# Input normalisation and transpose in `xprep`, the shift-state outputs, and the Tile scheduling mode

A Trainium2 kernel in Tile, reviewed for correctness before it was run.

## The reference

~~~python
import math
import jax, jax.numpy as jnp
from jax import lax
import numpy as np
D_MODEL = 1024
BATCH = 1
SEQ = 2048
DEPTH = 1
DEC_BATCH = 8
DEC_SEQ = 8
PAST_LEN = 16384
PAGE_SIZE = 128
MIX_W = D_MODEL
CONV_W = MIX_W // 2
RWKV_W = MIX_W - CONV_W
HEAD_DIM = 64
N_HEADS_RWKV = RWKV_W // HEAD_DIM
N_CONV_GROUPS = CONV_W // HEAD_DIM
CONV_K = 3
DECAY_LORA = 64
A_LORA = 64
CONV_COLS = 4 * CONV_W
RWKV_COLS = 4 * RWKV_W + DECAY_LORA + A_LORA
IN_COLS = CONV_COLS + RWKV_COLS
RMS_EPS = 1e-6
GN_EPS = 64e-5
DECAY_SCALE = math.exp(-0.5)
kernel_name = "hybrid_shortconv_rwkv7_decode_step"
def rms_norm(x, g):
    xf = x.astype(jnp.float32)
    y = xf * lax.rsqrt(jnp.mean(xf * xf, axis=-1, keepdims=True) + RMS_EPS)
    return (y * g.astype(jnp.float32)).astype(x.dtype)
def wkv7_scan(r, w, k, v, kk, a, s0):
    def step(S, inp):
        r_t, w_t, k_t, v_t, kk_t, a_t = inp
        sa = jnp.einsum('bhij,bhj->bhi', S, -kk_t)
        S = (S * w_t[:, :, None, :] + sa[..., :, None] * (kk_t * a_t)[..., None, :]
             + v_t[..., :, None] * k_t[..., None, :])
        o = jnp.einsum('bhij,bhj->bhi', S, r_t)
        return S, o
    xs = tuple(jnp.swapaxes(t, 0, 1) for t in (r, w, k, v, kk, a))
    s_fin, o = lax.scan(step, s0, xs)
    return jnp.swapaxes(o, 0, 1), s_fin
def mixer_layer(x, conv_buf, shift_prev, wkv0, norm_g, w_in, mu_shift, conv_w, w_dec2, w0,
                w_a2, a0, k_k, k_a, r_k, lnx_g, lnx_b, w_out):
    bsz, T, _ = x.shape
    xn = rms_norm(x, norm_g)
    p = xn @ w_in
    pc, pr = p[..., :CONV_COLS], p[..., CONV_COLS:]
    h = pc[..., 0:CONV_W]
    bg = pc[..., CONV_W:2 * CONV_W]
    cg = pc[..., 2 * CONV_W:3 * CONV_W]
    gc = pc[..., 3 * CONV_W:]
    u = cg * h
    u_ext = jnp.concatenate([conv_buf.astype(u.dtype), u], axis=1)
    z = (conv_w[0] * u_ext[:, 0:T] + conv_w[1] * u_ext[:, 1:T + 1]
         + conv_w[2] * u_ext[:, 2:T + 2])
    y_conv = bg * z * jax.nn.silu(gc)
    new_conv = u_ext[:, -(CONV_K - 1):]
    pr_first = shift_prev.astype(xn.dtype) @ w_in[:, CONV_COLS:]
    pr_prev = jnp.concatenate([pr_first[:, None], pr[:, :-1]], axis=1)
    pr = pr + mu_shift * (pr_prev - pr)
    new_shift = xn[:, -1]
    o0 = 3 * RWKV_W
    r = pr[..., 0:RWKV_W]
    k = pr[..., RWKV_W:2 * RWKV_W]
    v = pr[..., 2 * RWKV_W:o0]
    wl = pr[..., o0:o0 + DECAY_LORA]
    al = pr[..., o0 + DECAY_LORA:o0 + DECAY_LORA + A_LORA]
    gr = pr[..., o0 + DECAY_LORA + A_LORA:]
    f32 = jnp.float32
    decay = jnp.exp(-DECAY_SCALE * jax.nn.sigmoid((w0 + jnp.tanh(wl) @ w_dec2).astype(f32)))
    a = jax.nn.sigmoid((a0 + al @ w_a2).astype(f32))
    hs = (bsz, T, N_HEADS_RWKV, HEAD_DIM)
    rf = r.astype(f32).reshape(hs)
    kf = k.astype(f32)
    vf = v.astype(f32).reshape(hs)
    kk = (kf * k_k.astype(f32)).reshape(hs)
    kk = kk / jnp.maximum(jnp.sqrt(jnp.sum(kk * kk, axis=-1, keepdims=True)), 1e-12)
    kf = (kf * (1.0 + (a - 1.0) * k_a.astype(f32))).reshape(hs)
    af = a.reshape(hs)
    wf = decay.reshape(hs)
    o, s_fin = wkv7_scan(rf, wf, kf, vf, kk, af, wkv0.astype(f32))
    mean = jnp.mean(o, axis=-1, keepdims=True)
    var = jnp.mean(jnp.square(o - mean), axis=-1, keepdims=True)
    on = ((o - mean) * lax.rsqrt(var + GN_EPS)).reshape(bsz, T, RWKV_W)
    on = on * lnx_g.astype(f32) + lnx_b.astype(f32)
    bonus = jnp.sum(rf * kf * r_k.astype(f32), axis=-1, keepdims=True) * vf
    y_rwkv = (on + bonus.reshape(bsz, T, RWKV_W)).astype(x.dtype) * jax.nn.silu(gr)
    y = jnp.concatenate([y_conv, y_rwkv], axis=-1) @ w_out
    return x + y, new_conv, new_shift, s_fin.astype(wkv0.dtype)
def setup_inputs(seed: int = 0) -> dict:
    key = jax.random.key(seed)
    ks = jax.random.split(key, 24)
    f = jnp.float32
    nrm = lambda i, shape, s: jax.random.normal(ks[i], shape, f) * s
    return {
        "x_prompt": nrm(0, (BATCH, SEQ, D_MODEL), 1.0),
        "x_sample": nrm(1, (DEC_BATCH, DEC_SEQ, D_MODEL), 1.0),
        "state_conv": nrm(2, (DEPTH, DEC_BATCH, CONV_K - 1, CONV_W), 1.0),
        "state_shift": nrm(3, (DEPTH, DEC_BATCH, D_MODEL), 1.0),
        "state_wkv": nrm(4, (DEPTH, DEC_BATCH, N_HEADS_RWKV, HEAD_DIM, HEAD_DIM), 0.5),
        "norm_g": 1.0 + nrm(5, (DEPTH, D_MODEL), 0.02),
        "w_in": nrm(6, (DEPTH, D_MODEL, IN_COLS), D_MODEL ** -0.5),
        "mu_shift": jax.random.uniform(ks[7], (DEPTH, RWKV_COLS), f, 0.0, 1.0),
        "conv_w": nrm(8, (DEPTH, CONV_K, CONV_W), CONV_K ** -0.5),
        "w_dec2": nrm(9, (DEPTH, DECAY_LORA, RWKV_W), 0.1),
        "w0": nrm(10, (DEPTH, RWKV_W), 0.5) + 1.0,
        "w_a2": nrm(11, (DEPTH, A_LORA, RWKV_W), 0.1),
        "a0": nrm(12, (DEPTH, RWKV_W), 0.1),
        "k_k": 0.85 + nrm(13, (DEPTH, RWKV_W), 0.05),
        "k_a": 1.0 + nrm(14, (DEPTH, RWKV_W), 0.05),
        "r_k": nrm(15, (DEPTH, N_HEADS_RWKV, HEAD_DIM), 0.1),
        "lnx_g": 1.0 + nrm(16, (DEPTH, RWKV_W), 0.02),
        "lnx_b": nrm(17, (DEPTH, RWKV_W), 0.02),
        "w_out": nrm(18, (DEPTH, MIX_W, D_MODEL), MIX_W ** -0.5),
        "final_norm_g": 1.0 + nrm(19, (D_MODEL,), 0.02),
    }
def reference(x_prompt, x_sample, state_conv, state_shift, state_wkv, norm_g, w_in, mu_shift,
              conv_w, w_dec2, w0, w_a2, a0, k_k, k_a, r_k, lnx_g, lnx_b, w_out, final_norm_g):
    dt = x_prompt.dtype
    hp, hs = x_prompt, x_sample
    conv_p, shift_p, wkv_p, conv_s, shift_s, wkv_s = [], [], [], [], [], []
    for l in range(DEPTH):
        params = (norm_g[l], w_in[l], mu_shift[l], conv_w[l], w_dec2[l], w0[l], w_a2[l], a0[l],
                  k_k[l], k_a[l], r_k[l], lnx_g[l], lnx_b[l], w_out[l])
        hp, cp, sp, wp = mixer_layer(
            hp, jnp.zeros((BATCH, CONV_K - 1, CONV_W), dt), jnp.zeros((BATCH, D_MODEL), dt),
            jnp.zeros((BATCH, N_HEADS_RWKV, HEAD_DIM, HEAD_DIM), state_wkv.dtype), *params)
        hs, cs, ss, ws = mixer_layer(hs, state_conv[l], state_shift[l], state_wkv[l], *params)
        conv_p.append(cp); shift_p.append(sp); wkv_p.append(wp)
        conv_s.append(cs); shift_s.append(ss); wkv_s.append(ws)
    y_prompt = rms_norm(hp, final_norm_g)
    y_sample = rms_norm(hs, final_norm_g)
    return (y_prompt, y_sample, jnp.stack(conv_p), jnp.stack(shift_p), jnp.stack(wkv_p),
            jnp.stack(conv_s), jnp.stack(shift_s), jnp.stack(wkv_s))
_first_inputs = setup_inputs
def setup_inputs(seed=0):
    import zlib
    import numpy as np
    out = dict(_first_inputs(seed))
    spreads = {}
    factors = {}
    for name, (base, spread) in spreads.items():
        noise = np.random.default_rng([zlib.crc32(name.encode()), seed]).standard_normal(out[name].shape)
        drawn = base * np.exp(spread * noise) if base else spread * noise
        out[name] = __import__('jax').numpy.asarray(drawn.astype(out[name].dtype))
    for name, factor in factors.items():
        out[name] = (out[name] * factor).astype(out[name].dtype)
    return out
_narrow_inputs = setup_inputs
def setup_inputs(seed=0):
    out = dict(_narrow_inputs(seed))
    wider = {'k_k': 6.25, 'lnx_g': 10.43, 'lnx_b': 11.02, 'final_norm_g': 3.19}
    for name, times in wider.items():
        mean = out[name].mean()
        out[name] = (mean + times * (out[name] - mean)).astype(out[name].dtype)
    return out
_drawn_inputs = setup_inputs
def setup_inputs(seed=0):
    import zlib
    import numpy as np
    out = dict(_drawn_inputs(seed))
    spreads = {}
    factors = {}
    for name, (base, spread) in spreads.items():
        noise = np.random.default_rng([zlib.crc32(name.encode()), seed]).standard_normal(out[name].shape)
        drawn = base * np.exp(spread * noise) if base else spread * noise
        out[name] = __import__('jax').numpy.asarray(drawn.astype(out[name].dtype))
    for name, factor in factors.items():
        out[name] = (out[name] * factor).astype(out[name].dtype)
    return out
~~~

## The kernel before

This version passed the check below.

Parts that the change does not touch are left out, as marked.

~~~python
import math
from contextlib import ExitStack
import concourse.bass as bass
import concourse.tile as tile
from concourse import mybir
from concourse._compat import with_exitstack
F32 = mybir.dt.float32
F32R = mybir.dt.float32r
BF16 = mybir.dt.bfloat16
I32 = mybir.dt.int32
AF = mybir.ActivationFunctionType
ALU = mybir.AluOpType
PSUM = bass.MemoryType.PSUM
DRAM = bass.MemoryType.DRAM
D = 1024
CW = 512
HD = 64
KT = D // 128
SEQ = 2048
NB, NS = 8, 8
SAMP = NB * NS
NPAIR = 4
CH = 64
HALF = SEQ // 2
CONV_COLS = 4 * CW
DS = math.exp(-0.5)
RMS_EPS = 1e-6
GN_EPS = 64e-5
MAGIC = float(0x5F3759DF)
TW = 386
C_ID, C_BONES, C_HSEL = 0, 128, 256
NCONST = 258
C_MASK, C_SMASK, C_SCM, C_SCS, C_BM = 0, 128, 256, 640, 704
NMASK = 712
P_MU, P_KK, P_KA, P_RK, P_LG, P_LB, P_W0, P_A0, P_CW = 0, 17, 21, 25, 29, 33, 37, 41, 45
NPRM = 57
def constants():
    import numpy as np
    c = np.zeros((128, NCONST), np.float32)
    m = np.zeros((128, NMASK), np.float32)
    p = np.arange(128)
    s = p % 64
    t = np.arange(64)
    c[:, C_ID:C_ID + 128] = p[:, None] == p[None, :]
    strict = (s[:, None] < t[None, :])
    incl = (s[:, None] <= t[None, :])
    same = (s[:, None] // 8 == t[None, :] // 8)
    m[:, C_MASK:C_MASK + 64] = strict
    m[:, C_MASK + 64:C_MASK + 128] = incl
    m[:, C_SMASK:C_SMASK + 64] = strict & same
    m[:, C_SMASK + 64:C_SMASK + 128] = incl & same
    c[:, C_BONES:C_BONES + 128] = (p[:, None] // 64) == (p[None, :] // 64)
    c[:, C_HSEL] = p < 64
    c[:, C_HSEL + 1] = p >= 64
    m[:, C_SCM:C_SCM + 384] = (np.arange(384) % 64 != 0)[None, :]
    m[:, C_SCS:C_SCS + 64] = (t % 8 != 0)[None, :]
    m[:, C_BM:C_BM + 8] = (s[:, None] // 8) == np.arange(8)[None, :]
    return c, m
class Blk:
    def __init__(self, i, cols, c0, np_, p0, samp, base):
        self.i, self.cols, self.c0, self.np, self.p0, self.samp = i, cols, c0, np_, p0, samp
        self.o = base + p0
        self.t0 = 0 if samp else self.o
        self.nt = np_ + (SAMP if samp else 0)
        self.ch0 = p0 // CH
        self.nch = np_ // CH
def half_blocks(hf):
    if hf == 0:
        return [Blk(0, 330, 74, 256, 0, True, SAMP), Blk(1, 384, 0, 384, 256, False, SAMP),
                Blk(2, 384, 0, 384, 640, False, SAMP)]
    return [Blk(0, 256, 0, 256, 0, False, 0), Blk(1, 384, 0, 384, 256, False, 0),
            Blk(2, 384, 0, 384, 640, False, 0)]
@with_exitstack
def trunk_kernel(ctx, tc, I, O):
    nc = tc.nc
    act, dve, pe, pool, sync = nc.scalar, nc.vector, nc.tensor, nc.gpsimd, nc.sync
    pools = {}
    for nm in ("const", "xn", "w", "half", "pair", "tmp", "small", "ch"):
        pools[nm] = ctx.enter_context(tc.tile_pool(name=nm, bufs=1))
    psum = ctx.enter_context(tc.tile_pool(name="psum", bufs=1, space=PSUM))
    dram = ctx.enter_context(tc.tile_pool(name="dram", bufs=1, space=DRAM))
    cnt = [0]
    def T(pool, shape, tag, bufs=1, dt=F32):
        cnt[0] += 1
        return pools[pool].tile(shape, dt, tag=tag, bufs=bufs, name=f"{tag}_{cnt[0]}")
    def PS(shape, tag, bufs):
        cnt[0] += 1
        return psum.tile(shape, F32, tag=tag, bufs=bufs, name=f"{tag}_{cnt[0]}")
    def AX(shape):
        return PS(shape, "ax", 2)
    def CX(shape):
        return PS(shape, "cx", 1)
    def tmp():
        return T("tmp", [128, TW], "t", 7)
    def copy(out, in_, scale=1.0, bias=0.0):
        act.activation(out=out, in_=in_, func=AF.Copy, scale=scale, bias=bias)
    def stt(out, in0, scalar, in1, op0=ALU.mult, op1=ALU.mult, eng=dve):
        eng.scalar_tensor_tensor(out=out, in0=in0, scalar=scalar, in1=in1, op0=op0, op1=op1)
    def tt(out, in0, in1, op):
        dve.tensor_tensor(out=out, in0=in0, in1=in1, op=op)
    def mul(out, in0, in1):
        tt(out, in0, in1, ALU.mult)
    def mm(out, lhsT, rhs, start=True, stop=True):
        pe.matmul(out, lhsT=lhsT, rhs=rhs, start=start, stop=stop)
    yd = [[dram.tile([D, bl.nt], F32, name=f"yd{hf}{bl.i}") for bl in half_blocks(hf)] for hf in range(2)]
    cst = T("const", [128, NCONST], "cst")
    warm = T("small", [128, 1], "ss", 2)
    pool.memset(warm, 0.0)
    act.activation(out=warm, in_=warm, func=AF.Square)
    ident = cst[:, C_ID:C_ID + 128]
    bones = cst[:, C_BONES:C_BONES + 128]
    hsel = cst[:, C_HSEL:C_HSEL + 2]
    msk = T("const", [128, NMASK], "msk", 1, BF16)
    bmask = msk[:, C_BM:C_BM + 8]
    def rowtile():
        return T("half", [128, HALF + SAMP], "la0", 1)[:, :D]
    prm = T("const", [128, NPRM], "prm")
    stc = T("const", [128, 4, 16], "stc")
    def load_params():
        act.dma_start(out=cst[:, 128:], in_=I["consts"][:, 128:])
        act.dma_start(out=prm, in_=I["params"])
        act.dma_start(out=stc, in_=I["state_conv"])
    def load_masks():
        for q in range(2):
            m = slice(q * NMASK // 2, (q + 1) * NMASK // 2)
            t = tmp()[:, :NMASK // 2]
            act.dma_start(out=t, in_=I["masks"][:, m])
            pool.tensor_copy(out=msk[:, m], in_=t)
    def pcol(base, i):
        return prm[:, base + i:base + i + 1]
    omm = T("const", [128, 17], "omm")
    nkk = T("const", [128, 4], "nkk")
    hwa = T("const", [128, 8], "hwa")
    hka = T("const", [128, 4], "hka")
    c0 = T("const", [128, 4], "c0")
    carry = T("const", [128, 17], "carry")
    ucarry = T("const", [128, 4, 2], "ucarry")
    pool.memset(ucarry, 0.0)
    def derive():
        dve.tensor_scalar(out=omm, in0=prm[:, P_MU:P_MU + 17], scalar1=-1.0, scalar2=1.0, op0=ALU.mult, op1=ALU.add)
        dve.tensor_scalar(out=nkk, in0=prm[:, P_KK:P_KK + 4], scalar1=-1.0, scalar2=None, op0=ALU.mult)
        dve.tensor_scalar(out=hwa, in0=prm[:, P_W0:P_W0 + 8], scalar1=0.5, scalar2=None, op0=ALU.mult)
        dve.tensor_scalar(out=hka, in0=prm[:, P_KA:P_KA + 4], scalar1=0.5, scalar2=None, op0=ALU.mult)
        dve.tensor_scalar(out=c0, in0=hka, scalar1=-1.0, scalar2=1.0, op0=ALU.mult, op1=ALU.add)
    sst = []
    for p in range(NPAIR):
        t = T("const", [128, 64], f"sst{p}")
        pool.memset(t, 0.0)
        sst.append(t)
    def rsqrt(x, n, rows=128, tag="x"):
        w = {"g": 6, "n": 3, "x": 1}[tag]
        nb = 2
        y = T("small", [128, w], "nwy" + tag, nb)[:rows, :n]
        a = T("small", [128, w], "nwa" + tag, nb)[:rows, :n]
        dve.tensor_scalar(out=a.bitcast(I32), in0=x.bitcast(I32), scalar1=1, scalar2=None,
                          op0=ALU.logical_shift_right)
        dve.tensor_scalar(out=y.bitcast(I32), in0=a.bitcast(I32), scalar1=-1.0, scalar2=MAGIC,
                          op0=ALU.mult, op1=ALU.add)
        for _ in range(3):
            mul(a, y, y)
            stt(a, a, -0.5, x)
            stt(y, a, 1.5, y, ALU.add, ALU.mult)
        return y
    def split(hi, lo, src, eng=dve):
        copy(hi, src)
        eng.tensor_tensor(out=lo, in0=src, in1=hi.bitcast(F32), op=ALU.subtract)
    WR = T("w", [128, KT, 128], "wr", 1)
    def xprep(hf):
        grow = rowtile()
        if hf == 1:
            act.dma_start(out=grow, in_=I["norm_g"].partition_broadcast(128).rearrange("p a d -> p (a d)"))
        if hf == 0:
            act.dma_start(out=cst[:, 0:128], in_=I["consts"][:, 0:128])
        xh, xl = [], []
        stage = [0]
        def staging():
            stage[0] += 1
            if stage[0] == (5, 3)[hf] or stage[0] == 11:
                return T("half", [128, HALF + SAMP], "la1", 1)[:, :D]
            if stage[0] == 5:
                return WR.rearrange("p k c -> p (k c)")
            if stage[0] == 6 and hf == 0:
                return T("pair", [128, 32, 32], "na", 1).rearrange("p a b -> p (a b)")
            return T("half", [128, 1108], "hp", 4)[:, :D]
        for bl in half_blocks(hf):
            h = T("xn", [128, KT, bl.cols], f"xh{bl.i}", 1, F32R)
            l = T("xn", [128, KT, bl.cols], f"xl{bl.i}", 1, F32R)
            xh.append(h)
            xl.append(l)
            rows = []
            if bl.samp:
                rows.append((I["x_sample"], SAMP, bl.c0 + 128))
            for i in range(bl.np // 128):
                tok = hf * HALF + bl.p0 + i * 128
                rows.append((I["x_prompt"][tok:tok + 128, :], 128, bl.c0 + i * 128))
            ss = T("small", [128, 3], "ssx", 2)[:, :len(rows)]
            if bl.samp:
                pool.memset(ss, 1.0)
            xts = []
            for j, (src, n, o) in enumerate(rows):
                xt = staging()[:n]
                sync.dma_start(out=xt, in_=src)
                junk = l[:n, :, o:o + 128]
                if hf == 1:
                    junk = T("ch", [128, KT, 128], "c2", 4, BF16)
                act.activation(out=junk, in_=xt.rearrange("p (k c) -> p k c", k=KT), func=AF.Square,
                               accum_out=ss[:n, j:j + 1])
                xts.append(xt)
            if bl.samp:
                sync.dma_start(out=grow, in_=I["norm_g"].partition_broadcast(128).rearrange("p a d -> p (a d)"))
                sr = T("small", [128, 144], "sub", 1)[:, :KT * NB].rearrange("p (k b) -> p k b", k=KT)
                act.dma_start(out=sr, in_=I["state_shift"])
                load_params()
            dve.tensor_scalar(out=ss, in0=ss, scalar1=1.0 / D, scalar2=RMS_EPS, op0=ALU.mult, op1=ALU.add)
            r = rsqrt(ss, len(rows), 128, "n")
            for j, xt in enumerate(xts):
                n = rows[j][1]
                if bl.i and j == 2:
                    copy(xt, xt, scale=r[:n, j:j + 1])
                    pool.tensor_tensor(out=xt, in0=xt, in1=grow[:n], op=ALU.mult)
                else:
                    stt(xt, xt, r[:n, j:j + 1], grow[:n])
            if bl.samp:
                pool.memset(h[:, :, 72:74].bitcast(F32), 0.0)
                pool.memset(l[:, :, 72:74].bitcast(F32), 0.0)
                hv = h[:, :, 0:72].rearrange("p k (b j) -> p k b j", j=9)
                lv = l[:, :, 0:72].rearrange("p k (b j) -> p k b j", j=9)
                split(hv[:, :, :, 0], lv[:, :, :, 0], sr)
                xt = xts.pop(0)
                rows.pop(0)
                pool.dma_start(out=O["shift_s"], in_=xt[7:SAMP:8, :])
                ps = AX([128, KT, SAMP])
                for k in range(KT):
                    pe.transpose(out=ps[:, k, :], in_=xt[:, k * 128:(k + 1) * 128], identity=ident[:SAMP, :SAMP])
                split(hv[:, :, :, 1:9], lv[:, :, :, 1:9], ps.rearrange("p k (b j) -> p k b j", j=8))
            for xt, (_, _, o) in zip(xts, rows):
                for q in range(2):
                    ps = AX([128, 4, 128])
                    for k in range(4):
                        kk = q * 4 + k
                        pe.transpose(out=ps[:, k, :], in_=xt[:, kk * 128:(kk + 1) * 128], identity=ident)
                    split(h[:, q * 4:q * 4 + 4, o:o + 128], l[:, q * 4:q * 4 + 4, o:o + 128], ps)
            if hf == 1 and bl.i == 2:
                act.dma_start(out=O["shift_p"], in_=xts[-1][127:128, :])
        return xh, xl
    wsp = dram.tile([33, 2, 128, KT, 128], F32, name="wsp")
    def load_w(src, col=None, hf=0):
        wh = T("w", [128, KT, 128], "wh", 2, F32R)
        wl = T("w", [128, KT, 128], "wl", 2, F32R)
        if hf == 1:
            pool.dma_start(out=wh, in_=wsp[col, 0])
            pool.dma_start(out=wl, in_=wsp[col, 1])
            return wh, wl
        for q in range(2):
            wr = WR[:, q * 4:q * 4 + 4, :]
            sync.dma_start(out=wr, in_=src[:, q * 4:q * 4 + 4, :])
            split(wh[:, q * 4:q * 4 + 4, :], wl[:, q * 4:q * 4 + 4, :], wr, pool)
        sync.dma_start(out=wsp[col, 0], in_=wh.bitcast(F32))
        sync.dma_start(out=wsp[col, 1], in_=wl.bitcast(F32))
        return wh, wl
    def project(xs, hf, *tiles):
        ws = [load_w(I["w_in"][col // 128], col // 128, hf) for col, _ in tiles]
        for bl in half_blocks(hf):
            for (wh, wl), (_, evac) in zip(ws, tiles):
                xh, xl = xs[0][bl.i], xs[1][bl.i]
                ps = PS([128, bl.cols], "pj", 2)
                for k in range(KT):
                    mm(ps, wh[:, k, :], xh[:, k, :], start=(k == 0), stop=False)
                    mm(ps, wh[:, k, :], xl[:, k, :], start=False, stop=False)
                    mm(ps, wl[:, k, :], xh[:, k, :], start=False, stop=(k == KT - 1))
                evac(bl, ps)
                yield
    def s9(ap):
        return ap[:, 0:72].rearrange("p (b j) -> p b j", j=9)
    def s8(ap):
        return ap[:, 0:64].rearrange("p (b j) -> p b j", j=8)
    def conv_group(xs, hf, g):
        sp = 80 if hf == 0 else 0
        u = T("half", [128, 1108], "hp", 4)
        z = T("half", [128, 1108], "hp", 4)
        us = u[:, 0:80].rearrange("p (b j) -> p b j", j=10)
        up = u[:, sp:sp + 2 + HALF]
        def ev_h(bl, ps):
            if bl.samp:
                copy(us[:, :, 2:10], s9(ps)[:, :, 1:9])
                copy(us[:, :, 0:2], stc[:, g, :].rearrange("p (b j) -> p b j", j=2))
            if bl.i == 0:
                copy(up[:, 0:2], ucarry[:, g, :])
            copy(up[:, 2 + bl.p0:2 + bl.p0 + bl.np], ps[:, bl.c0:bl.cols])
        def ev_c(bl, ps):
            if bl.samp:
                mul(us[:, :, 2:10], us[:, :, 2:10], s9(ps)[:, :, 1:9])
                for b in range(1):
                    zs = s8(z)
                    copy(zs, us[:, :, 0:8], scale=pcol(P_CW, g))
                    stt(zs, us[:, :, 1:9], pcol(P_CW, 4 + g), zs, ALU.mult, ALU.add)
                    stt(zs, us[:, :, 2:10], pcol(P_CW, 8 + g), zs, ALU.mult, ALU.add)
                cs = T("small", [128, 8, 2], "csv")
                copy(cs, us[:, :, 8:10])
                act.dma_start(out=O["conv_s"][:, g, :], in_=cs.rearrange("p b j -> p (b j)"))
            a, n = bl.p0, bl.np
            cur = up[:, 2 + a:2 + a + n]
            mul(cur, cur, ps[:, bl.c0:bl.cols])
            zp = z[:, bl.o:bl.o + n]
            copy(zp, up[:, a:a + n], scale=pcol(P_CW, g))
            for j in (1, 2):
                t = tmp()[:, 0:n]
                copy(t, up[:, a + j:a + j + n], scale=pcol(P_CW, 4 * j + g))
                pool.tensor_tensor(out=zp, in0=zp, in1=t, op=ALU.add)
            if bl.i == 2:
                copy(ucarry[:, g, :], up[:, HALF:HALF + 2])
                if hf == 1:
                    act.dma_start(out=O["conv_p"][:, g, :], in_=ucarry[:, g, :])
        def each(bl, fn):
            if bl.samp:
                fn(s8(z), lambda ps: s9(ps)[:, :, 1:9], lambda t: s8(t))
            fn(z[:, bl.o:bl.o + bl.np], lambda ps: ps[:, bl.c0:bl.cols], lambda t: t[:, 0:bl.np])
        def ev_b(bl, ps):
            each(bl, lambda zz, f, _: mul(zz, zz, f(ps)))
        def ev_g(bl, ps):
            def one(zz, f, ft):
                t = ft(tmp())
                act.activation(out=t, in_=f(ps), func=AF.Tanh, scale=0.5)
                stt(t, t, 1.0, f(ps), ALU.add, ALU.mult)
                mul(zz, zz, t)
            each(bl, one)
            sync.dma_start(out=yd[hf][bl.i][g * 128:(g + 1) * 128, :], in_=z[:, bl.t0:bl.t0 + bl.nt])
        yield from project(xs, hf, (g * 128, ev_h))
        yield from project(xs, hf, (2 * CW + g * 128, ev_c))
        if hf == 0 and g == NPAIR - 1:
            yield from project(xs, hf, (CW + g * 128, ev_b), (3 * CW + g * 128, ev_g))
        else:
            yield from project(xs, hf, (CW + g * 128, ev_b))
            yield from project(xs, hf, (3 * CW + g * 128, ev_g))
    def shifter(hf, i, dst):
        state = {}
        def ev(bl, ps):
            mb = state.pop("mb", None)
            if mb is None:
                mb = tmp()
                if hf == 1:
                    copy(mb[:, 0:1], carry[:, i:i + 1])
            n = bl.cols
            copy(mb[:, 1:1 + n], ps, scale=pcol(P_MU, i))
            if bl.i < 2:
                nx = tmp()
                state["mb"] = nx
                copy(nx[:, 0:1], ps[:, n - 1:n], scale=pcol(P_MU, i))
            elif hf == 0:
                copy(carry[:, i:i + 1], mb[:, n:n + 1])
            om = omm[:, i:i + 1]
            out, after = dst(bl)
            if bl.samp:
                stt(s8(out), s9(ps)[:, :, 1:9], om, s9(mb[:, 1:])[:, :, 0:8], ALU.mult, ALU.add)
            po = SAMP if bl.samp else 0
            stt(out[:, po:po + bl.np], ps[:, bl.c0:n], om, mb[:, bl.c0:n], ALU.mult, ALU.add)
            if after is not None:
                after()
# ... lines 359 to 362 left out
    def heads():
        return ((0, slice(0, 64)), (1, slice(64, 128)))
    def rwkv_pair(S, xs, la, *first):
        hf, p = S.hf, S.p
# ... lines 367 to 371 left out
        rr = T("half", [128, 1108], "hp", 4)
        ws = tmp()[:, 0:256]
        sync.dma_start(out=ws, in_=I["w_da"][p])
        wdh, wdl = (T("pair", [128, 256], n, 1, F32R) for n in ("wdh", "wdl"))
        split(wdh, wdl, ws, pool)
        S.bls = half_blocks(hf)
        def btiles(tag, per, shape=None):
            return [T("pair", [128, per * mx], f"{tag}{i}", 1) if shape is None else
                    T("pair", [128, mx] + shape, f"{tag}{i}", 1) for i, mx in enumerate((5, 6, 6))]
        S.v, S.sg, S.bv = (btiles(t, 64) for t in ("v", "sg", "bv"))
        S.L = [btiles(f"L{h}", 0, [128]) for h in range(2)]
        S.AB = btiles("AB", 0, [128])
        S.bk = btiles("bk", 0, [2, 64])
        S.Q = T("small", [128, 17], "Q", 2)
        S.wc = T("small", [128, 16], "wc", 2)
        S.wcs = T("small", [128, 8], "wcs", 2) if samp else None
        W = {}
        def decays(bl):
            w = T("tmp", [128, 390], "W", 2)
            o = 72 if bl.samp else 0
            wp = w[:, o:o + bl.nch * 65].rearrange("p (c j) -> p c j", j=65)
            ws = w[:, 0:72].rearrange("p (b j) -> p b j", j=9)
            pool.memset(wp[:, :, 0:1], 1.0)
            if bl.samp:
                pool.memset(ws[:, :, 0:1], 1.0)
            W[bl.i] = (wp, ws)
        def parts(bl):
            r = []
            e = 0
            if bl.samp:
                r.append((0, SAMP, slice(0, 1), W[bl.i][1], 8))
                e = 1
            r.append((bl.o, bl.np, slice(e, e + bl.nch), W[bl.i][0], 64))
            return r
        def after_k(bl):
            t0, nt = bl.t0, bl.nt
            pd, pa = AX([128, nt]), AX([128, nt])
            for ps, cs, l in ((pd, slice(0, 128), la[0]), (pa, slice(128, 256), la[1])):
                mm(ps, wdh[:, cs], l[:, t0:t0 + nt], start=True, stop=False)
                mm(ps, wdl[:, cs], l[:, t0:t0 + nt], start=False, stop=True)
            decays(bl)
            td, ta, cum, wi, cc, sq = tmp(), tmp(), tmp(), tmp(), tmp(), tmp()
            kb = k[:, t0:t0 + nt]
            act.activation(out=td[:, :nt], in_=pd, func=AF.Tanh, scale=0.5, bias=hwa[:, p:p + 1])
            copy(td[:, :nt], td[:, :nt], scale=0.5, bias=0.5)
            act.activation(out=ta[:, :nt], in_=pa, func=AF.Tanh, scale=0.5, bias=hwa[:, 4 + p:5 + p])
# ... lines 418 to 533 left out
        yield from vg
    def subst(na, x, n, par):
        rows = na.shape[0]
        cw = x.shape[1]
# ... lines 538 to 546 left out
    def store_blocks(S, bl):
        if bl.i == 0:
            cnt[0] += 1
            S.dn = dram.tile([2, 2, 16, 32, 32], F32, tag="dn", bufs=2, name=f"dn_{cnt[0]}")
# ... lines 551 to 556 left out
    def inverse(S):
# ... lines 558 to 583 left out
        dx = dram.tile([2, 2, 16, 16, 2, 32], F32, tag="dx", bufs=2, name=f"dx_{cnt[0]}")
# ... lines 585 to 637 left out
    def wkv(S):
        hf, p, cb = S.hf, S.p, S.cb
        def chunk(bi, c, q, wc, bt, sv, i, po, nxt, pc, sample=None):
            L, AB = [S.L[h][bi] for h in range(2)], S.AB[bi]
# ... lines 642 to 686 left out
        for gi, (bl, ca, n) in enumerate(groups):
            e = 1 if bl.samp else 0
            if ca == e:
                po = PS([128, bl.nch, 64], "oo", 1)
                if bl.i:
                    ob = T("ch", [128, 6, 64], "c2", 4)
            nbt, nsv = bt, sv
            pc = chain_banks()
# ... lines 695 to 710 left out
        if hf == 1:
            sync.dma_start(out=O["wkv_p"][p], in_=sst[p])
    def sample_chunk(S, chunk, ob):
        p = S.p
        s0 = T("ch", [128, 8, 64], "c2", 4)[:, :8]
        act.dma_start(out=s0, in_=I["state_wkv"][p])
        bt, sv = group_tiles(S, 0, 0, 1)
        pool.memset(sv[0:64, 0, 0, :], 0.0)
        pool.memset(sv[64:128, 0, 1, :], 0.0)
        pp_ = CX([128, 8, 2, 8])
        for b in range(8):
            for h, hs in heads():
                mm(pp_[hs, b], s0[hs, b, :], S.L[h][0][hs, 0, :].rearrange("p (a t) -> p a t", a=2)[:, :, b * 8:b * 8 + 8])
        pts = T("ch", [128, 8, 64], "c2", 4)[:, :2]
        for a in range(2):
            copy(pts[:, a, :].rearrange("p (b j) -> p b j", j=8), pp_[:, :, a, :])
        pt = CX([128, 128])
        pe.transpose(out=pt, in_=pts.rearrange("p a t -> p (a t)"), identity=ident)
        xo = T("ch", [128, 8, 64], "c2", 4)[:, :2]
        for a in range(2):
            for h, hs in heads():
                copy(xo[hs, a, :], pt[a * 64:a * 64 + 64, hs])
        po = PS([128, 1, 64], "oo", 1)
        chunk(0, 0, 0, None, bt, sv, 0, po[:, 0], None, chain_banks(), sample=xo[:, 0, :])
        tt(ob[:, 0, :], po[:, 0], xo[:, 1, :], ALU.add)
        zm = T("ch", [128, 8, 64], "c2", 4)[:, :8]
        pm = CX([128, 8, 64])
        for h, hs in heads():
            mul(zm, sv[:, 0, h, :].unsqueeze(1).to_broadcast([128, 8, 64]),
                bmask.unsqueeze(2).to_broadcast([128, 8, 64]))
            mm(pm[hs], bt[:, 0, hs], zm)
            if h == 0:
                zm = T("ch", [128, 8, 64], "c2", 4)[:, :8]
        tt(s0, pm, s0, ALU.add)
        mul(s0, s0, S.wcs.unsqueeze(2).to_broadcast([128, 8, 64]))
        sync.dma_start(out=O["wkv_s"][p], in_=s0)
    def gn_out(S, ob, bl):
        e = 1 if bl.samp else 0
        n = bl.nch + e
        BV, SG = S.bv[bl.i], S.sg[bl.i]
        p = S.p
        st = T("small", [128, 9, 6], "st", 1)[:, :n]
        for i in range(n):
            dve.bn_stats(out=st[:, i, :], in_=ob[:, i, :])
        a = T("small", [128, 9], "ga", 1)[:, :n]
        m = T("small", [128, 9], "gm", 1)[:, :n]
        v = T("small", [128, 9], "gv", 1)[:, :n]
        tt(a, st[:, :, 1], st[:, :, 4], ALU.subtract)
        mul(a, a, a)
        tt(m, st[:, :, 1], st[:, :, 4], ALU.add)
        tt(v, st[:, :, 2], st[:, :, 5], ALU.add)
        stt(v, a, 16.0, v, ALU.mult, ALU.add)
        dve.tensor_scalar(out=v, in0=v, scalar1=1.0 / 64, scalar2=GN_EPS, op0=ALU.mult, op1=ALU.add)
        r = rsqrt(v, n, 128, "g")
        stt(m, m, -0.5, r)
        for i in range(n):
            act.activation(out=ob[:, i, :], in_=ob[:, i, :], func=AF.Identity, scale=r[:, i:i + 1],
                           bias=m[:, i:i + 1])
        yo = T("ch", [128, 8 * 64], "c2", 4)[:, :n * 64]
        m2 = bl.nch // 2
        pt = CX([128, m2, 128])
        for i in range(m2):
            pe.transpose(out=pt[:, i, :], in_=ob[:, e + 2 * i:e + 2 * i + 2, :].rearrange("p c v -> p (c v)"),
                         identity=ident)
        yv = yo[:, e * 64:].rearrange("p (i r t) -> p i r t", r=2, t=64)
        bvv = BV[:, e * 64:n * 64].rearrange("p (i r t) -> p i r t", r=2, t=64)
        for h, hs in heads():
            for par in range(2):
                stt(yv[hs, :, par, :], pt[par * 64:par * 64 + 64, :, hs], pcol(P_LG, p)[hs], bvv[hs, :, par, :],
                    ALU.mult, ALU.add)
        if e:
            pt = CX([64, 128])
            pe.transpose(out=pt, in_=ob[:, 0, :], identity=ident)
            for h, hs in heads():
                stt(yo[hs, 0:64], pt[:, hs], pcol(P_LG, p)[hs], BV[hs, 0:64], ALU.mult, ALU.add)
        stt(yo, yo, pcol(P_LB, p), SG[:, :n * 64], ALU.add, ALU.mult)
        sync.dma_start(out=yd[S.hf][bl.i][CW + p * 128:CW + (p + 1) * 128, :], in_=yo)
    def out_weights():
        woh, wol = [], []
        for i, (a, n) in enumerate(((0, 2), (2, 3), (5, 3))):
            h = T("xn", [128, n, D], f"xh{i}", 1, F32R)
            l = T("xn", [128, n, D], f"xl{i}", 1, F32R)
            for k in range(n):
                kk = a + k
                wr = T("half", [128, 1108], "hp", 4)[:, :D]
                sync.dma_start(out=wr, in_=I["w_out"][kk * 128:(kk + 1) * 128, :])
                split(h[:, k, :], l[:, k, :], wr, pool if k % 2 else dve)
                woh.append(h[:, k, :])
                wol.append(l[:, k, :])
        return woh, wol
    def out_tile(woh, wol, frow, ysrc, rows, xsrc, dst):
        yr = T("half", [128, HALF + SAMP], "la1", 1)[:, :D].rearrange("p (k t) -> p k t", k=KT)[:, :, :rows]
        sync.dma_start(out=yr, in_=ysrc.rearrange("(k p) t -> p k t", p=128))
        yh = T("w", [128, KT, 128], "wh", 2, F32R)[:, :, :rows]
        yl = T("w", [128, KT, 128], "wl", 2, F32R)[:, :, :rows]
        copy(yh, yr, scale=0.5)
        stt(yl, yr, 0.5, yh.bitcast(F32), ALU.mult, ALU.subtract)
        xt = T("half", [128, 1108], "hp", 4)[:, :D][:rows]
        sync.dma_start(out=xt, in_=xsrc)
        ss = T("small", [128, 2], "ss2", 2)[:rows]
        cnt[0] += 1
        j = cnt[0] % 2
        junk = WR[:rows, 4 * j:4 * j + 4, :].bitcast(BF16).rearrange("p k c -> p (k c)")
        for q in range(2):
            ps = PS([128, 512], "pj", 2)[:rows]
            cs = slice(q * 512, (q + 1) * 512)
            for k in range(KT):
                mm(ps, yh[:, k, :], woh[k][:, cs], start=(k == 0), stop=False)
                mm(ps, yh[:, k, :], wol[k][:, cs], start=False, stop=False)
                mm(ps, yl[:, k, :], woh[k][:, cs], start=False, stop=(k == KT - 1))
            tt(xt[:, cs], ps, xt[:, cs], ALU.add)
            act.activation(out=junk[:, cs], in_=xt[:, cs], func=AF.Square, accum_out=ss[:, q:q + 1])
        s = T("small", [128, 1], "ss", 2)[:rows]
        tt(s, ss[:, 0:1], ss[:, 1:2], ALU.add)
        dve.tensor_scalar(out=s, in0=s, scalar1=1.0 / D, scalar2=RMS_EPS, op0=ALU.mult, op1=ALU.add)
        r = rsqrt(s, 1, rows)
        stt(xt, xt, r, frow[:rows])
        act.dma_start(out=dst, in_=xt)
    def run(gen):
        for _ in gen:
            pass
    xs = xprep(0)
    derive()
    for s in range(8):
        hf, p = divmod(s, NPAIR)
        first = []
        if p == 0:
            la = [T("half", [128, HALF + SAMP], f"la{i}", 1, F32R) for i in range(2)]
            def la_block(bl):
                t = tmp()[:, :bl.nt]
                ts = slice(bl.t0, bl.t0 + bl.nt)
                def after():
                    act.activation(out=t[0:64], in_=t[0:64], func=AF.Tanh)
                    for i, hs in heads():
                        hi, lo = la[i][hs, ts], la[i][64 - 64 * i:128 - 64 * i, ts]
                        copy(hi, t[hs])
                        dve.tensor_tensor(out=lo, in0=t[hs], in1=hi.bitcast(F32), op=ALU.subtract)
                return t, after
            first.append((CONV_COLS + 3 * CW, shifter(hf, 12, la_block)))
            if s == 0:
                load_masks()
        S = Pair(hf, p)
        run(rwkv_pair(S, xs, la, *first))
        if s == 3:
            run(conv_group(xs, hf, p))
            xs = xprep(1)
        run(inverse(S))
        wkv(S)
        if s != 3:
            run(conv_group(xs, hf, p))
    woh, wol = out_weights()
    frow = rowtile()
    sync.dma_start(out=frow, in_=I["final_norm_g"].partition_broadcast(128))
    for hf in range(2):
        for bl in half_blocks(hf):
            e = SAMP if bl.samp else 0
            for i in range(bl.np // 128):
                t = slice(hf * HALF + bl.p0 + i * 128, hf * HALF + bl.p0 + (i + 1) * 128)
                out_tile(woh, wol, frow, yd[hf][bl.i][:, e + i * 128:e + (i + 1) * 128], 128, I["x_prompt"][t, :], O["y_p"][t, :])
    out_tile(woh, wol, frow, yd[0][0][:, 0:SAMP], SAMP, I["x_sample"], O["y_s"])
_OUTS = [("y_p", (SEQ, D)), ("y_s", (SAMP, D)), ("conv_p", (128, 4, 2)), ("shift_p", (1, D)),
         ("wkv_p", (NPAIR, 128, HD)), ("conv_s", (128, 4, 16)), ("shift_s", (NB, D)),
         ("wkv_s", (NPAIR, 128, NB, HD))]
def layout(inputs):
    import numpy as np
    def cols(name):
        return np.asarray(inputs[name]).reshape(-1, 128).T
    a = {n: np.asarray(inputs[n]) for n in inputs}
    r = {
        "consts": constants()[0],
        "masks": constants()[1],
        "params": np.concatenate([cols(n) for n in ("mu_shift", "k_k", "k_a", "r_k", "lnx_g", "lnx_b", "w0", "a0",
                                                    "conv_w")], axis=1),
        "w_da": np.concatenate([np.tile(a[n][0].reshape(64, NPAIR, 128).transpose(1, 0, 2), (1, 2, 1))
                                for n in ("w_dec2", "w_a2")], axis=2),
        "state_conv": a["state_conv"].reshape(NB * 2, 4, 128).transpose(2, 1, 0),
        "state_shift": a["state_shift"].reshape(NB, KT, 128).transpose(2, 1, 0),
        "state_wkv": a["state_wkv"].reshape(NB, NPAIR, 2, HD, HD).transpose(1, 2, 4, 0, 3).reshape(
            NPAIR, 128, NB, HD),
        "w_in": a["w_in"].reshape(KT, 128, -1, 128).transpose(2, 1, 0, 3),
        "w_out": a["w_out"][0],
        "norm_g": a["norm_g"],
        "final_norm_g": a["final_norm_g"],
        "x_prompt": a["x_prompt"][0],
        "x_sample": a["x_sample"].reshape(SAMP, D),
    }
    return {n: np.ascontiguousarray(v) for n, v in r.items()}
def kernel(**inputs):
    import concourse.bacc as bacc
    from concourse.bass_utils import run_bass_kernel_spmd
    nc = bacc.Bacc("TRN2", target_bir_lowering=False, num_devices=1)
    arrays, I, O = {}, {}, {}
    for name, a in layout(inputs).items():
        arrays[f"in_{name}"] = a
        I[name] = nc.dram_tensor(f"in_{name}", a.shape, mybir.dt.from_np(a.dtype), kind="ExternalInput").ap()
    for name, shape in _OUTS:
        O[name] = nc.dram_tensor(f"out_{name}", shape, F32, kind="ExternalOutput").ap()
    with tile.TileContext(nc) as tc:
        trunk_kernel(tc, I, O)
    r = run_bass_kernel_spmd(nc, [arrays], core_ids=[0])
    o = {name: r.results[0][f"out_{name}"].reshape(shape) for name, shape in _OUTS}
    return (o["y_p"].reshape(1, SEQ, D), o["y_s"].reshape(NB, NS, D),
            o["conv_p"].transpose(2, 1, 0).reshape(1, 1, 2, CW), o["shift_p"].reshape(1, 1, D),
            o["wkv_p"].reshape(1, 1, 8, HD, HD).transpose(0, 1, 2, 4, 3),
            o["conv_s"].transpose(2, 1, 0).reshape(1, NB, 2, CW), o["shift_s"].reshape(1, NB, D),
            o["wkv_s"].reshape(NPAIR, 2, HD, NB, HD).transpose(3, 0, 1, 4, 2).reshape(1, NB, 8, HD, HD))
~~~

## The change

The RMS scale is folded into the transpose: each 128-token tile of raw `x` is multiplied on TensorE by a diagonal matrix of its row scales, so one matmul scales and transposes together. `norm_g` becomes eight per-partition columns of `params`, applied when PSUM is split into the high and low float32r halves. The row-broadcast copy of `norm_g` and the elementwise pass over `x` disappear. The nine normalised rows needed for `shift_s` and `shift_p` are recomputed in a small `shift_rows` step, and the Tile context schedules with the timeline simulation.

~~~diff
--- before.py
+++ after.py
@@ -31,10 +31,10 @@
 C_ID, C_BONES, C_HSEL = 0, 128, 256
 NCONST = 258
 C_MASK, C_SMASK, C_SCM, C_SCS, C_BM = 0, 128, 256, 640, 704
 NMASK = 712
-P_MU, P_KK, P_KA, P_RK, P_LG, P_LB, P_W0, P_A0, P_CW = 0, 17, 21, 25, 29, 33, 37, 41, 45
-NPRM = 57
+P_MU, P_KK, P_KA, P_RK, P_LG, P_LB, P_W0, P_A0, P_CW, P_NG = 0, 17, 21, 25, 29, 33, 37, 41, 45, 57
+NPRM = 65
 def constants():
     import numpy as np
     c = np.zeros((128, NCONST), np.float32)
     m = np.zeros((128, NMASK), np.float32)
@@ -165,11 +165,8 @@
         copy(hi, src)
         eng.tensor_tensor(out=lo, in0=src, in1=hi.bitcast(F32), op=ALU.subtract)
     WR = T("w", [128, KT, 128], "wr", 1)
     def xprep(hf):
-        grow = rowtile()
-        if hf == 1:
-            act.dma_start(out=grow, in_=I["norm_g"].partition_broadcast(128).rearrange("p a d -> p (a d)"))
         if hf == 0:
             act.dma_start(out=cst[:, 0:128], in_=I["consts"][:, 0:128])
         xh, xl = [], []
         stage = [0]
@@ -206,44 +203,60 @@
                 act.activation(out=junk, in_=xt.rearrange("p (k c) -> p k c", k=KT), func=AF.Square,
                                accum_out=ss[:n, j:j + 1])
                 xts.append(xt)
             if bl.samp:
-                sync.dma_start(out=grow, in_=I["norm_g"].partition_broadcast(128).rearrange("p a d -> p (a d)"))
                 sr = T("small", [128, 144], "sub", 1)[:, :KT * NB].rearrange("p (k b) -> p k b", k=KT)
                 act.dma_start(out=sr, in_=I["state_shift"])
                 load_params()
             dve.tensor_scalar(out=ss, in0=ss, scalar1=1.0 / D, scalar2=RMS_EPS, op0=ALU.mult, op1=ALU.add)
             r = rsqrt(ss, len(rows), 128, "n")
-            for j, xt in enumerate(xts):
-                n = rows[j][1]
-                if bl.i and j == 2:
-                    copy(xt, xt, scale=r[:n, j:j + 1])
-                    pool.tensor_tensor(out=xt, in0=xt, in1=grow[:n], op=ALU.mult)
-                else:
-                    stt(xt, xt, r[:n, j:j + 1], grow[:n])
+            dg = tmp()
+            offs, o = [], 0
+            for j, (_, n, _) in enumerate(rows):
+                dve.tensor_scalar(out=dg[:n, o:o + n], in0=ident[:n, :n], scalar1=r[:n, j:j + 1], scalar2=None,
+                                  op0=ALU.mult)
+                offs.append((o, n))
+                o += n
             if bl.samp:
                 pool.memset(h[:, :, 72:74].bitcast(F32), 0.0)
                 pool.memset(l[:, :, 72:74].bitcast(F32), 0.0)
                 hv = h[:, :, 0:72].rearrange("p k (b j) -> p k b j", j=9)
                 lv = l[:, :, 0:72].rearrange("p k (b j) -> p k b j", j=9)
                 split(hv[:, :, :, 0], lv[:, :, :, 0], sr)
                 xt = xts.pop(0)
-                rows.pop(0)
-                pool.dma_start(out=O["shift_s"], in_=xt[7:SAMP:8, :])
+                offs.pop(0)
                 ps = AX([128, KT, SAMP])
                 for k in range(KT):
-                    pe.transpose(out=ps[:, k, :], in_=xt[:, k * 128:(k + 1) * 128], identity=ident[:SAMP, :SAMP])
-                split(hv[:, :, :, 1:9], lv[:, :, :, 1:9], ps.rearrange("p k (b j) -> p k b j", j=8))
-            for xt, (_, _, o) in zip(xts, rows):
-                for q in range(2):
-                    ps = AX([128, 4, 128])
-                    for k in range(4):
-                        kk = q * 4 + k
-                        pe.transpose(out=ps[:, k, :], in_=xt[:, kk * 128:(kk + 1) * 128], identity=ident)
-                    split(h[:, q * 4:q * 4 + 4, o:o + 128], l[:, q * 4:q * 4 + 4, o:o + 128], ps)
-            if hf == 1 and bl.i == 2:
-                act.dma_start(out=O["shift_p"], in_=xts[-1][127:128, :])
+                    mm(ps[:, k, :], xt[:, k * 128:(k + 1) * 128], dg[:SAMP, 0:SAMP])
+                sx = T("ch", [128, KT, SAMP], "c2", 4)
+                tt(sx, ps, prm[:, P_NG:P_NG + KT].unsqueeze(2).to_broadcast([128, KT, SAMP]), ALU.mult)
+                split(hv[:, :, :, 1:9], lv[:, :, :, 1:9], sx.rearrange("p k (b j) -> p k b j", j=8))
+            for k in range(KT):
+                tag, nb = (("ax", 2), ("ax", 2), ("cx", 1), ("oo", 1))[k % (4 if hf == 0 else 3)]
+                ps = PS([128, bl.np], tag, nb)
+                for i, (xt, (o, n)) in enumerate(zip(xts, offs)):
+                    mm(ps[:, i * 128:(i + 1) * 128], xt[:, k * 128:(k + 1) * 128], dg[:, o:o + n])
+                hk = h[:, k, bl.c0:bl.c0 + bl.np]
+                copy(hk, ps, scale=pcol(P_NG, k))
+                stt(l[:, k, bl.c0:bl.c0 + bl.np], ps, pcol(P_NG, k), hk.bitcast(F32), ALU.mult, ALU.subtract)
         return xh, xl
+    def shift_rows():
+        n = NB + 1
+        xt = T("pair", [128, 32, 32], "na", 1).rearrange("p a b -> p (a b)")[:n]
+        sync.dma_start(out=xt[0:NB], in_=I["x_sample"][7:SAMP:8, :])
+        sync.dma_start(out=xt[NB:n], in_=I["x_prompt"][SEQ - 1:SEQ, :])
+        junk = T("ch", [128, D], "c2", 4, BF16)[:n]
+        s = T("small", [128, 1], "ss", 2)[:n]
+        act.activation(out=junk, in_=xt, func=AF.Square, accum_out=s)
+        dve.tensor_scalar(out=s, in0=s, scalar1=1.0 / D, scalar2=RMS_EPS, op0=ALU.mult, op1=ALU.add)
+        r = rsqrt(s, 1, n)
+        for q in range(2):
+            m = slice(q * 512, (q + 1) * 512)
+            g = T("ch", [128, 512], "c2", 4)[:n]
+            sync.dma_start(out=g, in_=I["norm_g"].partition_broadcast(n).rearrange("p a d -> p (a d)")[:, m])
+            stt(xt[:, m], xt[:, m], r, g)
+        act.dma_start(out=O["shift_s"], in_=xt[0:NB])
+        act.dma_start(out=O["shift_p"], in_=xt[NB:n])
     wsp = dram.tile([33, 2, 128, KT, 128], F32, name="wsp")
     def load_w(src, col=None, hf=0):
         wh = T("w", [128, KT, 128], "wh", 2, F32R)
         wl = T("w", [128, KT, 128], "wl", 2, F32R)
@@ -853,8 +866,10 @@
         run(rwkv_pair(S, xs, la, *first))
         if s == 3:
             run(conv_group(xs, hf, p))
             xs = xprep(1)
+        if s == 0:
+            shift_rows()
         run(inverse(S))
         wkv(S)
         if s != 3:
             run(conv_group(xs, hf, p))
@@ -879,9 +894,9 @@
     r = {
         "consts": constants()[0],
         "masks": constants()[1],
         "params": np.concatenate([cols(n) for n in ("mu_shift", "k_k", "k_a", "r_k", "lnx_g", "lnx_b", "w0", "a0",
-                                                    "conv_w")], axis=1),
+                                                    "conv_w", "norm_g")], axis=1),
         "w_da": np.concatenate([np.tile(a[n][0].reshape(64, NPAIR, 128).transpose(1, 0, 2), (1, 2, 1))
                                 for n in ("w_dec2", "w_a2")], axis=2),
         "state_conv": a["state_conv"].reshape(NB * 2, 4, 128).transpose(2, 1, 0),
         "state_shift": a["state_shift"].reshape(NB, KT, 128).transpose(2, 1, 0),
@@ -904,9 +919,9 @@
         arrays[f"in_{name}"] = a
         I[name] = nc.dram_tensor(f"in_{name}", a.shape, mybir.dt.from_np(a.dtype), kind="ExternalInput").ap()
     for name, shape in _OUTS:
         O[name] = nc.dram_tensor(f"out_{name}", shape, F32, kind="ExternalOutput").ap()
-    with tile.TileContext(nc) as tc:
+    with tile.TileContext(nc, schedule_with_timeline_sim=True) as tc:
         trunk_kernel(tc, I, O)
     r = run_bass_kernel_spmd(nc, [arrays], core_ids=[0])
     o = {name: r.results[0][f"out_{name}"].reshape(shape) for name, shape in _OUTS}
     return (o["y_p"].reshape(1, SEQ, D), o["y_s"].reshape(NB, NS, D),
~~~

## The check

The check is the build for the chip, then a run in the instruction-level simulator with its race detector on. The run must end, and the outputs must be finite and agree with the reference within bounds. The ways it can end:

A. it passes
B. a data race: two accesses to the same memory (SBUF, PSUM or DRAM) that nothing orders, a PSUM bank conflict among them
C. a semaphore race: a wait that different increments can meet, or an increment or clear that is not ordered with a wait and can change what the wait sees
D. deadlock or hang: instructions wait on each other for ever, whether the build finds the cycle, the simulator stops, or the run times out
E. NaN or inf turns up in an output or on the way
F. wrong values: finite, but they differ from the reference by more than the check allows
G. a read of memory that was never written or still holds another tile's data, or an access out of bounds
H. the build refuses the kernel: no space, an operand or instruction that the hardware rules do not allow, or a check of the builder such as low-precision accumulation
I. the chip stops the program with an error

## The review, before the run

**Parameters.** The old columns are 17 + 7·4 + 12 = 57, so `P_NG` = 57. `cols("norm_g")` adds 8, giving `NPRM` = 65. Column k holds `norm_g[k*128:(k+1)*128]`, which matches partition d of the transposed slice k. `load_params()` fills `prm` in the sample block, before the first `pcol(P_NG, k)` or the broadcast in `tt(sx, ...)`.

**The diagonal `dg`.** `tmp()` is 386 columns wide. The sample block needs 64 + 128 + 128 = 320 and the others at most 384. The sample part writes `dg[:64, 0:64]`, and only that corner is read, through `dg[:SAMP, 0:SAMP]`. The prompt parts write all 128 partitions. After `offs.pop(0)` the sample block keeps offsets 64 and 192, paired with the two remaining `xts`. No unwritten byte is contracted, so no NaN can enter through 0·NaN.

**Matmul.** `mm(ps[:, i*128:...], xt[:, k*128:...], dg[:, o:o + n])` gives xt.T @ diag(r), shape [128, n]. Both operands are plain F32, so there is no float32r rounding of `x`. Every output is one product plus zeros.

**PSUM.** `PS([128, bl.np])` is at most 384 fp32, inside one bank, and the sample tile `[128, 8, 64]` is exactly 512. Several `start=True` matmuls share a bank. The Trainium skill's PSUM page says such a start clears the bits and not the data; nothing accumulates here, so this is harmless. Tags and buffer counts agree with their other users: `ax` 2, `cx` 1, `oo` 1. Each tile is evacuated before the next trip, so live counts stay within the slots. At half 1 the loop uses only `ax` and `cx`, between a finished `rwkv_pair` and `inverse`.

**Split.** `copy(hk, ps, scale=...)` rounds g·ps to float32r. `stt(l, ps, g, hk.bitcast(F32), mult, subtract)` leaves the remainder, the same form that `out_tile` uses for `yl`. The columns of `l` used as `junk` for the sum of squares in half 0 are all rewritten: 74:330 in the sample block and 0:384 in the others. Only one tensor input of each VectorE instruction is in PSUM.

**Staging slots.** `hp`, `la1`, `WR` and `na` hold at most three `xts` per block, as before; PE now reads the raw rows. Tile tracks these reads.

**`shift_rows`.** `7:SAMP:8` selects eight rows, t = 7 of each batch. Row 8 is the last prompt token. `rsqrt(s, 1, n)` slices its tiles to nine rows. The bf16 `junk` and the 512-wide `g` are each at most 2048 bytes, which fits `c2`. At most three `c2` tiles are involved, against four slots. Both shift outputs are written exactly once. The arithmetic is x·r·g, as in the reference.

**The `na` slot.** It has one buffer and `shift_rows` runs between `rwkv_pair(0)` and `inverse(0)`. If `rwkv_pair` filled `na` early and `inverse` still read it, `shift_rows` could take the slot only after those reads. The visible code stores blocks to `S.dn` in DRAM and passes `na` to `subst` as an argument. That points to `inverse` as the place where it is allocated, though those lines are not shown.

**SBUF space.** `prm` grows from 228 to 260 bytes per partition; no other tag grows. The visible tiles total roughly 198,000 bytes against about 208 KiB usable by the skill's SBUF page. The hidden tiles take part of the rest, so the margin is unknown, but the growth is about 32 bytes.

**Scheduling.** `schedule_with_timeline_sim=True` changes the order. First writes within a tag keep code order and live counts are feasible in that order, so a new order should not make a slot cycle. Semaphores remain Tile's own. The DRAM scratch (`wsp`, `yd`, `dn`, `dx`) consists of tracked tiles.

**Least trusted place:** the new scheduling option, together with the unseen uses of `na`.

Chances: A 82%, B 3%, C 1%, D 4%, E 1%, F 3%, G 1%, H 4%, I 1%.

Forecast: A

## The result

The version passed the check. It also gave the right result on a Trainium2 chip.

## Which parts matter

Each of these was run through the same check:

- the change without its part at lines 169 to 171 (from `grow = rowtile()`) of the kernel before: passed the check

## Why

One new risk is the contraction over tokens. A matmul against a diagonal matrix sums every row of `dg`, so an unwritten entry would be read even for good columns, which is ending G. For each row tile, `dve.tensor_scalar(out=dg[:n, o:o + n], in0=ident[:n, :n], ...)` writes the whole n × n square, zeros included.

In the sample block the squares sit at columns 0:64, 64:192 and 192:320 of a 386-wide tile. The first exists only on partitions 0 to 63, and the sample matmul reads only `dg[:SAMP, 0:SAMP]`. `offs.pop(0)` removes that entry together with `xts.pop(0)`. Without that pop, the first prompt tile would be paired with a 64-column square whose lower rows were never written (not run).

The arithmetic keeps the old order. `xt` holds raw x, the matmul gives x·r transposed, and `norm_g` follows as a per-partition scale. After the transpose the partition is the feature, and `cols("norm_g")` puts slice k in column `P_NG + k`. In the prompt tiles the high and low parts are taken from the same `ps` and the same `pcol(P_NG, k)`, so `l` is what `h` lost in rounding. A `P_NG` one too low would read written columns and give finite but wrong values (not run).

The reference multiplies `state_shift` by `w_in` without normalising it. The code sends `sr` straight into `split(hv[:, :, :, 0], lv[:, :, :, 0], sr)` and, in the sample columns, applies the gain only in forming `sx`, which fills positions 1:9.

The two shift outputs used to be copied from the scaled `xt`. The rows now stay raw, so leaving those DMAs in place would have stored unnormalised rows (not run). `shift_rows` reloads the nine rows, takes their own sum of squares and applies r and `norm_g`, as the reference does.

In PSUM the prompt tiles hold at most 384 fp32 and the sample tile exactly 512, so each is one bank. Several matmuls with `start=True` share a bank. The Trainium skill's PSUM page says this clears status bits and leaves the data, and every column is written by one matmul only.

Tags `ax`, `cx` and `oo` keep their buffer counts. In code order, the reads that evacuate a tile (two for a prompt tile, one for the sample tile) come before the tile that reuses its slot. Tile makes the later first write wait for those reads.

In SBUF, the raw rows of a block must now stay until all eight trips over `k` have read them. A block holds at most three. With the four `hp` slots plus `la1`, `na` and `WR`, no row in a block needs a slot held by another row of the same block. In half 0, for example, block 1 uses the fourth `hp` slot, `la1` and `na`. The next `hp` tile belongs to block 2, after block 0's reads in code.

The run that kept lines 169 to 171 of the old kernel passed as well. In that variant half 1 still loads `grow` from `norm_g`, but nothing reads it. Removing the load is therefore cleanup and not needed for the right result.

The evidence does not separate the other parts. No run shows the change without `schedule_with_timeline_sim=True`, and any lines that allocate or fill `na` in the pair and inverse steps are left out. The free space in SBUF is also not shown; the passing build shows only that the tiles fit.

## On a chip

This version also gave the right result on a Trainium2 chip, so correctness there does not rest on the simulator alone. Whether the new scheduling option or the folded scale makes it faster is not shown by anything above.

## The review in hindsight

The forecast was right. Its most useful step was the check of `dg`: offsets 0, 64 and 192, the sample corner read only through `dg[:SAMP, 0:SAMP]`, and the conclusion that "No unwritten byte is contracted". With the column count of `params` and the tag counts, that closed several faults the change could have brought in.

Two places were thinner than they read. "Each tile is evacuated before the next trip" holds in code order only. What keeps the slots safe in time is that Tile makes the reusing write wait for the earlier reads.

The review also did not check that the `state_shift` column must bypass the new gain. The line `split(hv[:, :, :, 0], lv[:, :, :, 0], sr)` and the reference's use of `shift_prev` settle it.

Its doubt about `na` and the scheduling option was fairly stated, since the lines that would decide the first are left out.

## What to carry to other kernels

When a row scale is folded into a matmul with a diagonal matrix, check that every entry of the contracted square is written, zeros included, and that partial tiles read only their own corner. Then list every other reader of the tile that used to hold the scaled rows, since it now holds raw data, and every operand that must not receive the scale. Where several starting matmuls share a PSUM bank, check that no two of them write the same partitions of a column and that no accumulation is open in that bank on the quadrants they write.
